# A change to a kernel

A Trainium2 kernel in Tile. Each change is traced through the code before it is run; then its result is given, and at the end why.

## The inputs

From the reference program:

~~~python
D_MODEL = 1024
BATCH = 1
SEQ = 256
DEPTH = 1
CHUNK = 64
Q_BLOCK = 128
HEAD_DIM = 64
D_MIX = D_MODEL
SB_HEADS = 8
SB_WIDTH = SB_HEADS * HEAD_DIM
RW_WIDTH = D_MIX - SB_WIDTH
RW_HEADS = RW_WIDTH // HEAD_DIM
DECAY_LORA = 64
AAA_LORA = 64
GATE_LORA = 128
RW_PROJ = 3 * RW_WIDTH + DECAY_LORA + AAA_LORA + GATE_LORA
PROJ_WIDTH = 3 * SB_WIDTH + RW_PROJ
D_FF = 2816
FFN_HALF = 0.5
RMS_EPS = 1e-6
LNX_EPS = 64e-5
GRID_W = 64
CTX_LEN = 256
EPS = 1e-6
N_HEADS = 8
HEAD_DIM_2 = D_MODEL // 16
QK_W = N_HEADS * 2 * HEAD_DIM_2
V_W = N_HEADS * 2 * HEAD_DIM_2
ATTN_SCALE = HEAD_DIM_2 ** -0.5
ROT_FREQS = HEAD_DIM_2 // 4
ROPE_BASE = 10000.0
LAMBDA_STD = 0.1
F_GROUPS = 4
F_GROUP_DIM = D_MODEL // 8
F_W = F_GROUPS * F_GROUP_DIM
Q_OFF = 0
K_OFF = Q_OFF + QK_W
V_OFF = K_OFF + QK_W
F_OFF = V_OFF + V_W
GA_OFF = F_OFF + F_W
GF_OFF = GA_OFF + D_MODEL
PROJ_W = GF_OFF + D_MODEL
N_GROUPS = 4
EXPERTS_PER_GROUP = 4
N_EXPERTS = N_GROUPS * EXPERTS_PER_GROUP
def setup_inputs(seed=0):
    out = dict(first_inputs(seed))
    for name, value in second_inputs(seed + 1).items():
        if name != "x":
            out[name + "_2"] = value
    return out
def setup_inputs(seed=0):
    import zlib
    import numpy as np
    out = dict(_drawn_inputs(seed))
    spreads = {}
    factors = {'sb_q_norm': 3.624,
     'sb_k_norm': 3.914,
     'rw_w2': 5.597,
     'rw_a0': 3.681,
     'rw_k_k': 4.615,
     'rw_k_a': 3.308,
     'rw_ln_w': 3.91,
     'rw_ln_b': 8.0,
     'norm_ffn2': 3.319,
     'b_mod_2': 3.524,
     'norm1_g_2': 8.0,
     'norm2_g_2': 6.545,
     'lam_q1_2': 64.0,
     'lam_k1_2': 64.0,
     'lam_q2_2': 5.192,
     'lam_k2_2': 4.702,
     'subln_g_2': 8.0,
     'b_router_group_2': 8.0,
     'b_router_expert_2': 8.0,
     'final_g_2': 8.106}
    for name, (base, spread) in spreads.items():
        noise = np.random.default_rng([zlib.crc32(name.encode()), seed]).standard_normal(out[name].shape)
        drawn = base * np.exp(spread * noise) if base else spread * noise
        out[name] = __import__('jax').numpy.asarray(drawn.astype(out[name].dtype))
    for name, factor in factors.items():
        out[name] = (out[name] * factor).astype(out[name].dtype)
    return out
~~~

## The kernel

This version passes the check below. Parts that the changes do not touch are left out, as marked.

~~~python
import itertools
import math
from contextlib import ExitStack
import numpy as np
import concourse.bass as bass
import concourse.tile as tile
from concourse import mybir
F32 = mybir.dt.float32
F32R = mybir.dt.float32r
I32 = mybir.dt.int32
AF = mybir.ActivationFunctionType
OP = mybir.AluOpType
# ... lines 13 to 17 left out
BIG = 1024.0
# ... lines 19 to 27 left out
def constants():
# ... lines 29 to 53 left out
    for nm, a in (("cn", np.cos(ang) / 16.0), ("sn", -np.sin(ang) / 16.0)):
        c[nm] = a.reshape(2, 128, 256).transpose(1, 0, 2).reshape(128, 512)
# ... lines 56 to 58 left out
    col = (np.arange(256) % 64).astype(np.float32)[:, None] * inv[None]
    cs = np.concatenate([np.cos(row), np.cos(row), np.cos(col), np.cos(col)], 1)
    sn = np.concatenate([-np.sin(row), np.sin(row), -np.sin(col), np.sin(col)], 1)
# ... lines 62 to 74 left out
CFG = dict(
    w={"c": 21.4, "z": 6.45, "t": 3.54, "x": 0.93, "u": 0.77, "p": 1.74, "q": 5.56, "e": 7, "a": 3.58,
       "v": 0.58, "o": 2.14, "g": 16.23, "m0": 0.93, "m": 4.02, "ss": 1.8, "prep": 20, "nt": 27.85, "c2": 1.01,
       "od": 1.94, "gp": 8.5, "gb": 1.04, "vx": 0.63, "vu": 0.93, "ot": 2.37, "lo": 0.49, "lm": 1.64,
       "xv": 0.31, "tf": 3.04},
    hp=100, hot={"r": 100, "c": 50, "w": 100, "a": 50},
    nm=17, m1=4,
    order=("sssssssssssssssssssssssssssssssssrrssssPrrrrrrrsrrrrrVrrrrrrrrrrrvvvvvvvvvvvvrvrvrvrvGarvrvvrvarrvrr"
           "rrrrrabbrrrrrrrbmCWrrrrmmaammabbbamaababbabrrmmambbrrarrmmarrbrampmbbpppaambmpppppaabbcwwwwbmwwwwbmw"
# ... lines 84 to 92 stand in the diff
def body(tc, I, out, dbg=None, stop=None, R=None):
    nc = tc.nc
    es = ExitStack()
    with es:
        try:
            _body(tc, nc, es, I, out, dbg or {}, stop, dict(CFG, **(R or {})))
        except Stop:
            pass
def _body(tc, nc, es, I, out, dbg, stop, R):
    pool = lambda name, bufs, **k: es.enter_context(tc.tile_pool(name=name, bufs=bufs, **k))
    cp = pool("cst", 1)
# ... lines 104 to 107 left out
    split = hs.enter_context(tc.tile_pool(name="split", bufs=1, reuse_waits="tile"))
    ph = ExitStack()
    es.enter_context(ph)
    PE, ACT, DVE, POOL = nc.tensor, nc.scalar, nc.vector, nc.gpsimd
    P = {"s": "", "tag": {"a": "s", "b": "s", "p": "r", "g": "r"}, "ps": 0, "n": 0, "n2": 0, "busy": False}
    gens, prio = {}, {}
    def phase(name):
        ph.close()
        P["pool"] = ph.enter_context(tc.tile_pool(name=name, bufs=1, reuse_waits="tile"))
        P["psum"] = ph.enter_context(tc.tile_pool(name="ps" + name, bufs=1, space=PSUM, reuse_waits="tile"))
# ... lines 118 to 120 left out
    def a4(name, dt=F32):
        return P["att"].tile([128, 1024], dt, name=name, tag="a4", bufs=R["att"]["4"])
    def a2(name, dt=F32):
        return P["att"].tile([128, 512], dt, name=name, tag="a2", bufs=R["att"]["2"])
    def alloc(kind, w, name, dt, tag=None):
        if kind == "2" and P.get("ffn2"):
            return a2(name, dt)
        t = (P["tag"].get(P["s"], P["s"]) if tag is None else tag) + kind
        if t not in P["b"]:
            t = kind
# ... lines 131 to 136 stand in the diff
        return alloc("1", 256, name, dt, tag)
    def sm(name, w=16):
        assert w <= 32
        return alloc("m", 32, name, F32, None)[:, :w]
    def pa(name):
        t = pp.tile([128, 512], F32, name=name, tag="A", bufs=4)
        return t
    def pc(name, t):
        t = P["psum"].tile([128, 1024], F32, name=name, tag=t, bufs=1)
# ... lines 146 to 150 left out
    def pc2(name, t=None):
        if t is None:
# ... lines 153 to 157 left out
        return [P["psum"].tile([128, 512], F32, name=name, tag=f"{t}{n}", bufs=1) for n in range(2)]
    def start(key, g, off=None):
        gens[key], prio[key] = g, None if off is None else tc.cur_priority + off
    def step(key, n=None):
        s0, p0 = P["s"], tc.cur_priority
        P["s"] = key
        if prio[key] is not None:
# ... lines 165 to 170 left out
    def f32(ap):
        return ap.bitcast(F32)
# ... lines 173 to 180 left out
    mm = PE.matmul
    def mm3(o, l, r, first, last):
        mm(o, l[0], r[0], start=first, stop=False)
        mm(o, l[0], r[1], start=False, stop=False)
        mm(o, l[1], r[0], start=False, stop=last)
    nraw = [0]
    def raw_tile():
        return st.tile([128, 2048], F32, name="raw", tag="raw", bufs=R["raw"])
# ... lines 189 to 191 left out
            raw = P["raw1"].tile([128, 2048], F32, name="rawa", tag="rawa", bufs=n[0])
# ... lines 193 to 200 left out
        raw = raw_tile()
# ... lines 202 to 206 left out
    def split_w(raw, i, sub=None, later=False):
        hi, lo = (split.tile([128, 1024], F32R, name=n, tag=n, bufs=R["hi"]) for n in ("hi", "lo"))
        r = raw[:, 1024 * i:1024 * i + 1024]
        with tc.high_priority(R["hp"] if P["ps"] else 1):
            ACT.activation(hi, r, AF.Copy)
            low = lambda: (sub or DVE).tensor_tensor(lo, r, f32(hi), op=OP.subtract)
            if not later:
                low()
        return hi, lo, low
    def picker(hl_, n):
        per = 1024 // n
        def w(k):
            s_ = slice(n * (k % per), n * (k % per) + n)
            return hl_[k // per][0][:, s_], hl_[k // per][1][:, s_]
        return w
    def chunk(src, nk, n):
        raw = load(src, nk, n)
        return picker([split_w(raw, i) for i in range(nk * n // 1024)], n)
    def cols(w, c0, n, k0=0, nk=8):
        return chunk(w[k0 * 128:(k0 + nk) * 128, c0:c0 + n], nk, n)
    def fm256(w, c0, h, l, nk=8, wk=None, ps=None):
        wk = wk() if wk else cols(w, c0, 256, 0, nk)
        ps = pa("pj") if ps is None else ps
        for f in range(2):
            for k in range(nk):
                wh, wl = wk(k)
# ... lines 233 to 238 stand in the diff
        P["busy"] = True
        wk = cols(w, c0, 256)
        ps = pa("pj")
        for f in range(2):
            for k in range(8):
                wh, wl = wk(k)
                s_ = slice(128 * f, 128 * f + 128)
                mm3(ps[:, 256 * f:256 * f + 256], (wh[:, s_], wl[:, s_]), (h(k), l(k)), k == 0, k == 7)
# ... lines 247 to 250 left out
    def proj_tm_steps(w, c0, h, l, ps):
        for kh in range(2):
# ... lines 253 to 255 left out
            wk = cols(w, c0, 512, 4 * kh, 4)
            for k in range(4):
                K = 4 * kh + k
                wh, wl = wk(k)
                for b in range(2):
                    s = slice(128 * b, 128 * b + 128)
                    mm(ps[b], h(K)[:, s], wh, start=K == 0, stop=False)
                    mm(ps[b], h(K)[:, s], wl, start=False, stop=False)
                    mm(ps[b], l(K)[:, s], wh, start=False, stop=K == 7)
# ... lines 265 to 298 left out
    def proj_tm(w, c0, h, l, ps, pre=None):
        for kh in range(2):
            wk = pre[kh]() if pre else cols(w, c0, 512, 4 * kh, 4)
            for k in range(4):
                K = 4 * kh + k
                wh, wl = wk(k)
# ... lines 305 to 310 left out
    def last3(wk, lh, ps, first, last):
        for b in range(len(ps)):
            for n in range(2):
                s_ = slice(512 * n, 512 * n + 512)
                for f in range(2):
                    wh, wl = wk(f)
                    mm3(ps[b][n], lh(f, b), (wh[:, s_], wl[:, s_]), first and f == 0, last and f == 1)
    def down256(w, j, lh, ps, first, last, by_block=False):
        wk = chunk(w[256 * j:256 * j + 256, :], 2, 1024)
# ... lines 320 to 322 left out
        for f, b in [(f, b) for f in range(2) for b in range(len(ps))]:
            wh, wl = wk(f)
            hh, ll = lh(f, b)
            for n in range(2):
                s_ = slice(512 * n, 512 * n + 512)
                mm(ps[b][n], hh, wh[:, s_], start=first and f == 0, stop=False)
                mm(ps[b][n], hh, wl[:, s_], start=False, stop=False)
            for n in range(2):
                s_ = slice(512 * n, 512 * n + 512)
                mm(ps[b][n], ll, wh[:, s_], start=False, stop=last and f == 1)
# ... lines 333 to 338 left out
    def run(g, n=None):
        k = 0
        while n is None or k < n:
# ... lines 342 to 347 left out
    c1 = cp.tile([128, CST1.shape[1]], F32, name="c1")
    vec = cp.tile([128, NV], F32, name="vec")
    C = lambda k: c1[:, OFF1[k][0]:OFF1[k][0] + OFF1[k][1]]
    V = lambda k, i=0, n=1: vec[:, VEC[k][0] + i:VEC[k][0] + i + n]
    x = []
    nc.sync.dma_start(vec, I["vecs"])
    for b in range(2):
        xb = cp.tile([128, D], F32, name=f"x{b}")
        nc.sync.dma_start(xb, I["x"][128 * b:128 * b + 128, :])
        x.append(xb)
    c1dma = lambda: nc.sync.dma_start(c1, I["cst1"])
    ones = cp.tile([128, 128], F32, name="ones")
    POOL.memset(ones, 1.0)
# ... lines 361 to 367 stand in the diff
    nones = cp.tile([128, 128], F32, name="nones")
    POOL.memset(nones, -1.0)
    tt = DVE.tensor_tensor
    top, bot = slice(0, 64), slice(64, 128)
    halves = (top, bot)
    def rsqrt(o, ss, scale, eps, n):
        ms = sm("ms", n)
        DVE.tensor_scalar(ms, ss, scale, eps, op0=OP.mult, op1=OP.add)
        POOL.tensor_tensor(o, ms, nhalf[:, :n], op=OP.pow)
    def mean_square(o, xb, scratch):
        ss, ms = sm("ss", 2), sm("ms", 1)
        for n in range(2):
            s_ = slice(512 * n, 512 * n + 512)
            ACT.activation(scratch[:, s_], xb[:, s_], AF.Square, scale=1.0 / 32, accum_out=ss[:, n:n + 1])
        POOL.tensor_scalar(ms, ss[:, 0:1], EPS, ss[:, 1:2], op0=OP.add, op1=OP.add)
        POOL.tensor_tensor(o, ms, nhalf[:, :1], op=OP.pow)
    def normed(xs, name):
        res, rss = [], []
        for b in range(2):
            xn, rs = t4(name), sm("rs", 1)
            mean_square(rs, xs[b], xn)
            res.append(xn)
            rss.append(rs)
        for b in range(2):
            for n in range(2):
# ... lines 393 to 410 stand in the diff
                PE.transpose(tslot(pss, k)[:, 128 * b:128 * b + 128], xn[b][:, 128 * k:128 * k + 128], ident)
        for k in range(8):
            src = tslot(pss, k)
            if bias is None:
                ACT.activation(h(k), src, AF.Copy, scale=sc(k))
                DVE.scalar_tensor_tensor(l(k), src, sc(k), f32(h(k)), op0=OP.mult, op1=OP.subtract)
            else:
                t = t1("tmod")
# ... lines 419 to 430 stand in the diff
        def square(b, n):
            ACT.activation(part(xn[b], n), part(xs[b], n), AF.Square, scale=1.0 / 32, accum_out=ss[b][:, n:n + 1])
        def rstd(b):
            ms = sm("ms", 1)
            POOL.tensor_scalar(ms, ss[b][:, 0:1], EPS, ss[b][:, 1:2], op0=OP.add, op1=OP.add)
            POOL.tensor_tensor(rs[b], ms, nhalf[:, :1], op=OP.pow)
        def scaled(b, n):
            DVE.tensor_scalar(part(xn[b], n), part(xs[b], n), rs[b], None, op0=OP.mult)
        def transposed(b):
            for k in range(8):
                PE.transpose(tslot(pss, k)[:, 128 * b:128 * b + 128], xn[b][:, 128 * k:128 * k + 128], ident)
        with tc.manual_schedule(engines={mybir.EngineType.Activation, mybir.EngineType.DVE, mybir.EngineType.Pool}):
            if evac is None:
                silu_c()
            raw, raw1 = load(src[0], nk, n, 2 if evac is None else 1), load(src[1], nk, n)
            ws = [None, None]
            for b in range(2):
                for m in range(2):
                    if evac:
                        evac(b, m)
                    if evac and (b, m) == R["f0"]:
                        ws[0] = split_w(raw, 0, None, True)
# ... lines 453 to 456 left out
            if ws[0] is None:
                ws[0] = split_w(raw, 0, None, True)
            ws[0][2]()
# ... lines 460 to 463 left out
            ts, lows = {}, []
            def low(k):
                if bias is None:
                    DVE.scalar_tensor_tensor(l(k), tslot(pss, k), sc(k), f32(h(k)), op0=OP.mult, op1=OP.subtract)
                else:
                    tt(l(k), ts[k], f32(h(k)), op=OP.subtract)
            for k in range(8):
                if k == fk:
                    ws[1] = split_w(raw, 1, POOL if R["fp"] else None)
                ps = tslot(pss, k)
                if bias is None:
                    ACT.activation(h(k), ps, AF.Copy, scale=sc(k))
                    low(k)
                else:
                    ts[k] = t1("tmod")
                    DVE.tensor_scalar(ts[k], ps, sc(k), bias(k), op0=OP.mult, op1=OP.add)
                    ACT.activation(h(k), ts[k], AF.Copy)
                    if k:
                        low(k - 1)
# ... lines 483 to 497 stand in the diff
        pend = None
        def down(j, hT, order=False):
            s_ = lambda f, b: slice(256 * f + 128 * b, 256 * f + 128 * b + 128)
            down256(wd, j, lambda f, b: (hT[0][:, s_(f, b)], hT[1][:, s_(f, b)]), acc, j == 0, j == nch - 1, order)
# ... lines 502 to 515 stand in the diff
            yield
        down(*pend, True)
        def add(b, n):
            o = xs[b][:, 512 * n:512 * n + 512]
            DVE.scalar_tensor_tensor(o, acc[b][n], 0.5, o, op0=OP.mult, op1=OP.add)
        M["evac"] = add
        yield
    SC = cp.tile([128, 8, 32], F32, name="SC")
    def silu_c():
        POOL.memset(SC, 0.0)
        for r, nm in ((0, "c"), (1, "cc")):
            ACT.activation(SC[:, :, r], V(nm, 0, 8), AF.Silu)
    modF = cp.tile([128, 3, 4, 4, 2], F32, name="modF")
    sh2p, sc2p, n2p = (cp.tile([128, 8], F32, name=n) for n in ("sh2p", "sc2p", "n2p"))
    mrow, mods, M = {}, {}, {}
    def mod_split(c):
        t = t2("brow")
        nc.sync.dma_start(t, bass.AP(tensor=I["brow"].tensor, offset=I["brow"].offset + 2048 * (c - 1),
                                     ap=[[512, 4], [0, 32], [1, 512]]))
        tt(t, t, mrow[c], op=OP.add)
        h_, l_ = t2("mh", F32R), t2("ml", F32R)
        split2(h_, l_, t)
# ... lines 538 to 547 left out
    def mod_bcast(hl_, j):
        pg, q = pa("gbp"), slice(32 * j, 32 * j + 1)
# ... lines 550 to 552 left out
    w2i = I["w_in_2"]
    col = lambda t: (lambda k: t[:, k:k + 1])
# ... lines 555 to 571 left out
    def modulation():
        mrs = [cp.tile([128, 512], F32, name=f"modr{i}") for i in range(2)]
        for c in range(3):
            mr = mrs[c % 2]
            for kh in range(2):
                ps = pa("modp")
                for k in range(4 * kh, 4 * kh + 4):
                    wm = loaded.pop((c, k), None)
                    if wm is None:
                        todo.remove((c, k))
                        raw = st.tile([128, 2048], F32, name="raw", tag="raw", bufs=R["raw"])
# ... lines 583 to 600 left out
            if c == 0:
                for r, p in ((0, ""), (1, "c")):
                    modv(p + "sh1", 0, r)
                    modv(p + "sc1", 1, r, "g1n")
            yield
        modv("sh2", 3, 0)
        modv("sc2", 4, 0, "g2n")
        yield
# ... lines 609 to 615 stand in the diff
            ss = sm("ssc", 1)
            ACT.activation(K4[b], K4[2 + b], AF.Square, accum_out=ss)
            rsqrt(rs[:, b:b + 1], ss, 1.0 / D, EPS, 1)
            DVE.tensor_scalar(K4[2 + b], K4[2 + b], rs[:, b:b + 1], None, op0=OP.mult)
        yield wait("c")
        for kp in range(4):
# ... lines 622 to 627 left out
            for kk in range(2):
                k = 2 * kp + kk
                t = t1("tmod")
                DVE.tensor_scalar(t, ps[:, 256 * kk:256 * kk + 256], mods["csc1"][:, k:k + 1], mods["csh1"][:, k:k + 1],
                                  op0=OP.mult, op1=OP.add)
                ACT.activation(h(k), t, AF.Copy)
                tt(l(k), t, f32(h(k)), op=OP.subtract)
            yield 0.5
        yield wait("c2")
        for i in range(4):
            ps = yield from fm256_steps(w2i, 1024 + 256 * i, h, l)
# ... lines 639 to 645 stand in the diff
            ACT.activation(K4[2 + b][:, 512 * n:512 * n + 512], ps[b], AF.Copy)
    start("m", modulation())
    KcT, Vc = K4[0:2], K4[2:4]
    phase("ffn")
    gain = lambda k: (lambda i: V(k, i))
    pre = lead(x, [I[n][:, 0:256] for n in ("ffn1_gate", "ffn1_up")], 8, 256, gain("n1"), fk=2)
    for i, _ in enumerate(swiglu(x, gain("n1"), I["ffn1_gate"], I["ffn1_up"], I["ffn1_down"], pre)):
# ... lines 653 to 659 stand in the diff
    psq = {c: fm256(I["w_in"], c, M["hT"], M["lT"], 8, w) for c, w in zip(FIRST, (w0, w1))}
    phase("mid")
    win = I["w_in"]
    v16 = lambda t, i: t[:, 512 * i:512 * i + 512].rearrange("p (n t) -> p n t", t=64)
    v8 = lambda t: t.rearrange("p (n t) -> p n t", t=128)
    h8 = lambda t: t.rearrange("p (h v) -> p h v", h=8)
    bc = lambda t: t[:, :, None].to_broadcast([128, 8, 64])
    c32 = lambda t: t.rearrange("p (n t) -> p n t", t=32)
    omu = cp.tile([128, 14], F32, name="omu")
    DVE.tensor_scalar(omu, V("mu", 0, 14), -1.0, 1.0, op0=OP.mult, op1=OP.add)
    def shift_mix(ps, xo, mu0):
        uom = [(ps[:, 256 * j:256 * j + 256], xo[:, 256 * j:256 * j + 256], mu0 + j) for j in range(2)]
        for u, o, m in uom:
            ACT.activation(o, u, AF.Copy, scale=omu[:, m:m + 1])
# ... lines 674 to 677 left out
    def win256(c):
        return psq[c] if c in psq else (yield from fm256_steps(win, c, M["hT"], M["lT"]))
    def proj4(c0, mu0, name, xo=None):
        xo = xo or t4(name)
        for i in range(2):
            ps = yield from win256(c0 + 256 * i)
            shift_mix(ps, xo[:, 512 * i:512 * i + 512], mu0 + 2 * i)
        M[name] = xo
        done()
    def rwkv():
        hT, lT = M["hT"], M["lT"]
        w2a = t2("w2a")
        nc.sync.dma_start(w2a[0:64], I["rw_w2"])
        nc.sync.dma_start(w2a[64:128], I["rw_a2"])
        xW = t2("xW")
        ps = yield from win256(3072)
# ... lines 694 to 701 left out
        sw, av = t4("sw"), t4("av")
# ... lines 703 to 722 left out
        for i in range(2):
            ps = pa("ssp")
            s_ = slice(512 * i, 512 * i + 512)
# ... lines 726 to 731 left out
        DVE.tensor_tensor_scan(cs, E1, sw, 0.0, op0=OP.mult, op1=OP.add)
        tt(sw, cs, sw, op=OP.subtract)
        ACT.activation(sq, sq, AF.Ln)
        ACT.activation(sq, sq, AF.Exp, scale=-0.5)
        ACT.activation(sw, sw, AF.Exp, scale=-KAP)
        ACT.activation(E1, cs, AF.Exp, scale=-KAP)
        ACT.activation(cs, cs, AF.Exp, scale=KAP)
        E2, E3 = cs, sw
        tt(kk, kk, sq, op=OP.mult)
# ... lines 741 to 746 left out
        tt(kf, kf, xK, op=OP.mult)
        tt(av, kk, av, op=OP.mult)
# ... lines 749 to 812 left out
        ps = pa("zp")
# ... lines 814 to 817 left out
        ps = pa("tp")
# ... lines 819 to 821 left out
        tt(T2, Tm, ps, op=OP.add)
# ... lines 823 to 870 left out
        for c in range(4):
# ... lines 872 to 882 left out
            pu = pa("pu")
# ... lines 884 to 892 left out
            if c < 3:
# ... lines 894 to 900 left out
                if c:
                    SP = t1("SP")
                    e1 = e1v[:, :, c:c + 1].to_broadcast([128, 4, 64])
# ... lines 904 to 936 left out
            DVE.scalar_tensor_tensor(kf[:, s], xR[:, s], V("rk", j), kf[:, s], op0=OP.mult, op1=OP.mult)
# ... lines 938 to 1030 left out
    def sb_attention():
        hT, lT = M["hT"], M["lT"]
        qk = []
        for c0 in (0, 512):
# ... lines 1035 to 1043 left out
        vs = t4("vs")
# ... lines 1045 to 1047 left out
        for q in qk:
            sq = t4("sq")
            ACT.activation(sq, q, AF.Square)
            for i in range(2):
                ps = pa("ssp")
                s_ = slice(512 * i, 512 * i + 512)
# ... lines 1054 to 1060 left out
        for q, sq, gain, scale in zip(qk, sqs, ("sbq", "sbk"), (0.125, 1.0)):
# ... lines 1062 to 1071 left out
        (qT, kT), vs, osb = M["sb"]
# ... lines 1073 to 1129 left out
    def rows_tm(w, h, l, ps, js=range(4)):
# ... lines 1131 to 1133 left out
    def rows_steps(w, h, l, ps, js):
        for j in js:
# ... lines 1136 to 1138 left out
            wk = chunk(w[256 * j:256 * j + 256, :], 2, 1024)
            for b in range(2):
                for n in range(2):
                    s_ = slice(512 * n, 512 * n + 512)
                    for f in range(2):
                        wh, wl = wk(f)
                        hl = [t(2 * j + f)[:, 128 * b:128 * b + 128] for t in (h, l)]
# ... lines 1146 to 1148 left out
    def mix_out():
        acc = M["acc"] = [None, None]
        for grp in range(2):
# ... lines 1152 to 1169 left out
            if grp == 0:
                for k in range(4):
                    for b in range(2):
                        s_, sc = pss[b][:, 128 * k:128 * k + 128], V("sbo", k)
# ... lines 1174 to 1181 left out
            yield from rows_steps(I["w_out"], kv(h), kv(l), acc, range(2 * grp, 2 * grp + 2))
    P["ps"] = 1
    P["free"] = ["C", "D"]
    def mod_steps():
        yield wait("m0")
        for _ in range(R["nm"]):
# ... lines 1188 to 1203 left out
    phase("blk")
    att = ExitStack()
    es.enter_context(att)
    P["att"] = att.enter_context(tc.tile_pool(name="att", bufs=1, side="right", reuse_waits="tile"))
    P["ffn2"] = True
    for i, _ in enumerate(swiglu(x, lambda k: V("n2", k), I["ffn2_gate"], I["ffn2_up"], I["ffn2_down"])):
        if i == 0:
            run(context_values(1))
        if i > 1 and i % 2 and todo:
# ... lines 1213 to 1219 stand in the diff
    run(gens["m"])
    lams = t1("lams")[0:1]
    nc.sync.dma_start(lams, I["lams"])
    l2 = sm("l2", 2)[0:1]
    lv = lams.rearrange("p (a b d) -> p a b d", a=2, b=2)
    lpp = t1("lpp")[0:1, 0:128].rearrange("p (a d) -> p a d", a=2)
    tt(lpp, lv[:, :, 0, :], lv[:, :, 1, :], op=OP.mult)
    DVE.tensor_reduce(l2, lpp, axis=AX.X, op=OP.add)
    ACT.activation(l2, l2, AF.Exp)
    nl = sm("nl", 1)[0:1]
    tt(nl, l2[:, 1:2], l2[:, 0:1], op=OP.subtract)
    DVE.tensor_scalar(nl, nl, LAM_INIT, None, op0=OP.subtract)
    ps = pa("nlp")
    mm(ps[:, 0:1], ones[0:1, :], nl, start=True, stop=True)
    nlam = cp.tile([128, 1], F32, name="nlam")
    DVE.tensor_copy(nlam, ps[:, 0:1])
    cA, cB = t4("cA"), a2("cB")
    nc.sync.dma_start(cA, I["cst2"][:, 0:1024])
    nc.sync.dma_start(cB, I["cst2"][:, 1024:1536])
# ... lines 1239 to 1248 left out
        tt(o, o, t, op=OP.add)
    QT, KlT, Vl = [], [], []
    def qk_proj(c0, dst, scale, w0=None):
        pend = None
        def tr(ro):
            q = a4("qk2T")
            for jj in range(2):
# ... lines 1256 to 1260 left out
                ACT.activation(q[:, 512 * jj:512 * jj + 512], pt, AF.Copy, scale=scale)
            dst.append(q)
        for n in range(2):
            ps = pc2("qkp")
            yield from proj_tm(w2i, c0 + 512 * n, hT, lT, ps, None if n else w0)
# ... lines 1266 to 1275 left out
    def v_proj():
        Vl.extend([a4("Vl") for _ in range(2)])
        for n in range(2):
            ps = pc2("vlp")
            yield from proj_tm(w2i, 2048 + 512 * n, hT, lT, ps)
            for b in range(2):
                ACT.activation(Vl[b][:, 512 * n:512 * n + 512], ps[b], AF.Copy)
    gk, gq = qk_proj(1024, KlT, 1.0, w0), qk_proj(0, QT, 0.125)
    gv = v_proj()
    run(gk, 5)
    run(gq, 1)
    run(gk)
    run(gq, 4)
# ... lines 1289 to 1295 stand in the diff
    def side_bank():
        side_n[0] += 1
        return P["psum"].tile([128, 512], F32, name="pj", tag=f"D{side_n[0] % 2}", bufs=1)
    sub = sm("sub", 1)
    DVE.tensor_scalar(sub, V("subln"), 1.0 - LAM_INIT, None, op0=OP.mult)
    sq8, ss8, aT_ = t1("sq8")[:, 0:128], [sm("ss8", 8) for _ in range(2)], []
    def attention():
        pav = {}
        def front(h, qb):
            p, ss = [], sm("sse", 2)
            sc = [pa("scp") for _ in range(2)]
            for n, kT in enumerate((KcT, KlT)):
                for ps, half in zip(sc, halves):
                    mm(ps[:, 256 * n:256 * n + 256], tl(QT, h)[half, 128 * qb:128 * qb + 128], tl(kT, h)[half],
                       start=True, stop=True)
            for i, ps in enumerate(sc):
                mx = sm("mx", 1)
                DVE.tensor_reduce(mx, ps, axis=AX.X, op=OP.max, negate=True)
                e = a2("pe")
                ACT.activation(e, ps, AF.Exp, bias=mx, accum_out=ss[:, i:i + 1])
                p.append(e)
            rc, cf = sm("rc", 2), sm("cf", 1)
            DVE.reciprocal(rc, ss)
# ... lines 1319 to 1321 left out
        def back(h, qb, a, rc):
# ... lines 1323 to 1326 left out
            pt = pa("aT")
            for kb in range(4):
                PE.transpose(pt[:, 128 * kb:128 * kb + 128], a[:, 128 * kb:128 * kb + 128], ident)
            aT = a2("aT")
            ACT.activation(aT, pt, AF.Copy)
            hv = slice(128 * (h % 4), 128 * (h % 4) + 128)
            for kb in range(4):
                mm(pav[qb][:, hv], aT[:, 128 * kb:128 * kb + 128], vsrc(kb, h), start=kb == 0, stop=kb == 3)
            o = heads[qb][:, 128 * h:128 * h + 128]
            DVE.tensor_scalar(o, pav[qb][:, hv], rc[:, 0:1], None, op0=OP.mult)
            ACT.activation(sq8, o, AF.Square, accum_out=ss8[qb][:, h:h + 1])
        def norm(n):
            for b in range(2):
                rs = sm("rs8", 4)
                rsqrt(rs, ss8[b][:, 4 * n:4 * n + 4], 1.0 / 128, EPS, 4)
                hv = heads[b][:, 512 * n:512 * n + 512].rearrange("p (h d) -> p h d", h=4)
                tt(hv, hv, rs[:, :, None].to_broadcast([128, 4, 128]), op=OP.mult)
        def turn(n):
            ps = [side_bank() for _ in range(2)]
            for b in range(2):
# ... lines 1347 to 1353 stand in the diff
                DVE.scalar_tensor_tensor(l_[:, o], src, sub, f32(h_[:, o]), op0=OP.mult, op1=OP.subtract)
            aT_.append((h_, l_))
        prev = None
        for h in range(8):
            for qb in range(2):
                cur = (h, qb) + front(h, qb)
# ... lines 1360 to 1368 left out
        back(*prev)
        norm(1)
        for i in (2, 3):
            gate_a(i)
        turn(1)
    rows = lambda n: bass.AP(tensor=I[n].tensor, offset=I[n].offset, ap=[[0, 128], [1, I[n].shape[1]]])
# ... lines 1375 to 1381 stand in the diff
            ACT.activation(fT[:, 512 * i:512 * i + 512], fm256(w2i, 3072 + 256 * i, hT, lT, ps=side_bank()), AF.Copy)
            yield
        AB = [t4("AB") for _ in range(2)]
        for b in range(2):
            for gg in range(2):
                ps = pa("fft")
# ... lines 1388 to 1391 left out
                ACT.activation(AB[b][:, 512 * gg:512 * gg + 512], ps, AF.Copy)
            yield
        for gg in range(2):
# ... lines 1395 to 1402 left out
            s_ = slice(512 * gg, 512 * gg + 512)
            split2(foh[:, s_], fol[:, s_], ps)
            yield
        fo = (lambda k: foh[:, 256 * k:256 * k + 256]), (lambda k: fol[:, 256 * k:256 * k + 256])
        for i in range(4):
            sg = t2("sg")
            ACT.activation(sg, fm256(w2i, 4608 + 256 * i, hT, lT, ps=side_bank()), AF.Tanh, scale=0.5)
            yield
            pF = fm256(I["w_four_out_2"], 256 * i, fo[0], fo[1], 4, ps=side_bank())
            gated(yF[i // 2][:, 512 * (i % 2):512 * (i % 2) + 512], sg, pF)
# ... lines 1413 to 1422 left out
    def router():
        nc.sync.dma_start(wr[:, :, 0:4], I["w_router_group_2"].rearrange("(k p) n -> p k n", p=128))
        nc.sync.dma_start(wr[:, :, 4:20], I["w_router_expert_2"].rearrange("(k p) n -> p k n", p=128))
        nc.sync.dma_start(rbias, rows("rb"))
        nc.sync.dma_start(n2p.rearrange("p (h j) -> p h j", h=2),
                          bass.AP(tensor=I["n2row"].tensor, offset=I["n2row"].offset, ap=[[4, 128], [512, 2], [1, 4]]))
        DVE.tensor_copy(ltr[:, 0:128], C("lt"))
        DVE.tensor_copy(ltr[:, 128:256], ones)
        shw, shs = t1("shw")[:, 0:160].rearrange("p (k n) -> p k n", k=8), sm("shs", 20)
        b8 = lambda t: t[:, :, None].to_broadcast([128, 8, 20])
        tt(shw, wr, b8(sh2), op=OP.mult)
        DVE.tensor_reduce(shs, shw.rearrange("p k n -> p n k"), axis=AX.X, op=OP.add)
        tt(wr, wr, b8(sc2), op=OP.mult)
        ps = pa("rbp")
# ... lines 1437 to 1439 left out
    for i in itertools.count():
# ... lines 1441 to 1445 left out
        if i == R["mi"]:
            mhl = [mod_split(c) for c in (1, 2)]
            onesr = t1("onesr", F32R)[:, 0:128]
            ACT.activation(onesr, ones, AF.Copy)
    run(gf_)
    att.close()
    P["raw1"] = es.enter_context(tc.tile_pool(name="raw1", bufs=1, side="right", reuse_waits="tile"))
    g1b, g2b = K4[1], K4[3]
    part = lambda t, n: t[:, 512 * n:512 * n + 512]
    for n in range(2):
# ... lines 1456 to 1462 stand in the diff
        ya = t2("ya")
        gated(ya, sga[i // 2][:, s_], pA)
        tt(ya, ya, yF[i // 2][:, s_], op=OP.add)
        for f in range(2):
            k, yf = 2 * i + f, ya[:, 256 * f:256 * f + 256]
            ACT.activation(yh(k), yf, AF.Copy, scale=0.5)
            DVE.scalar_tensor_tensor(yl(k), yf, 0.5, f32(yh(k)), op0=OP.mult, op1=OP.subtract)
    acc = [pc2("acc") for _ in range(2)]
    rows_tm(I["w_out_2"], yh, yl, acc)
    L, rsx = cp.tile([128, 2, 20], F32, name="L"), cp.tile([128, 2], F32, name="rsx")
    xnh, xnl, xT = H[0:2], H[2:4], [t4("xT") for _ in range(2)]
# ... lines 1474 to 1476 left out
    def x_add(b):
        ss, ms = sm("ss", 2), sm("ms", 1)
# ... lines 1479 to 1483 left out
        POOL.tensor_scalar(ms, ss[:, 0:1], EPS, ss[:, 1:2], op0=OP.add, op1=OP.add)
        POOL.tensor_tensor(rsx[:, b:b + 1], ms, nhalf[:, :1], op=OP.pow)
# ... lines 1486 to 1508 left out
    rk, sel = cp.tile([128, 2, 5, 4], F32, name="rk"), cp.tile([128, 2, 4], F32, name="sel")
    m16 = cp.tile([128, 2, 16], F32R, name="m16")
    by4 = lambda t: t.rearrange("p b (g e) -> p b g e", g=4)
# ... lines 1512 to 1517 left out
        tt(gt, vj, vi, op=OP.is_gt)
        tt(eq, vj, vi, op=OP.is_equal)
        tt(eq, eq, tri, op=OP.mult)
        tt(gt, gt, eq, op=OP.add)
# ... lines 1522 to 1538 left out
    P["raw2"] = hs.enter_context(tc.tile_pool(name="raw2", bufs=1, reuse_waits="tile"))
    mp = phase("moe")
    def s3(name, n=4):
        return sm(name, 2 * n).rearrange("p (b n) -> p b n", b=2)
    b4 = lambda t, n=4: t[:, :, None].to_broadcast([128, 2, n])
    g4 = lambda t: t[:, :, :, None].to_broadcast([128, 2, 4, 4])
    e4 = lambda t: t[:, :, None, :].to_broadcast([128, 2, 4, 4])
    big = lambda name, dt=F32: mp.tile([128, 2, 16], dt, name=name, tag=name, bufs=1)
    pr = pa("rank")
    mm(pr[:, 0:16], ltr[:, 0:128], m16[:, 0, :], start=True, stop=True)
    mm(pr[:, 16:32], ltr[:, 128:256], m16[:, 0, :], start=True, stop=False)
    mm(pr[:, 16:32], ltr[:, 0:128], m16[:, 1, :], start=False, stop=True)
    oh = [alloc("oh", 1024, "oh", F32R, "") for _ in range(2)]
    def one_hot(b, e0, n):
        tt(oh[b].rearrange("p (e s) -> p e s", e=16)[:, e0:e0 + n],
           C("iota")[:, None, 0:64].to_broadcast([128, n, 64]),
           pr[:, 16 * b + e0:16 * b + e0 + n, None].to_broadcast([128, n, 64]), op=OP.is_equal)
    for b in range(2):
# ... lines 1557 to 1607 stand in the diff
    novi = mp.tile([1, 1], I32, name="novi", tag="novi", bufs=1)
    xe, hps, yaccs, hTs, backs = {}, {}, {}, {}, {}
    experts = (I["w_exp_gate_2"], I["w_exp_up_2"], I["w_exp_down_2"])
    def gather(p):
        t = alloc("xe", 2048, "xe", F32, "")
        for u in range(2):
            xe[p + u] = lambda k, u=u: t[:, 256 * k + 128 * u:256 * k + 128 * u + 128]
        for k in range(8):
            if k % 2 == 0:
                ps = pa("gat")
            o, s_ = ps[:, 256 * (k % 2):256 * (k % 2) + 256], slice(128 * k, 128 * k + 128)
            for i, w in enumerate((xnh, xnl)):
                for b in range(2):
                    mm(o, w[b][:, s_], oh[b][:, 128 * p:128 * p + 256], start=i + b == 0, stop=i + b == 2)
# ... lines 1622 to 1624 left out
    def places():
        ps = pa("gsl")
        for p in range(8):
            o = ps[:, 4 * p:4 * p + 4].rearrange("p (h i) -> p h i", h=2)
            for b in range(2):
                mm(o, oh[b][:, 128 * p:128 * p + 128], ghl[:, b, :, 2 * (p % 2):2 * (p % 2) + 2], start=b == 0, stop=b == 1)
        v = ps[:, 0:32].rearrange("p (q h i) -> p q h i", h=2, i=2)
        for u, s_ in enumerate(halves):
            DVE.tensor_copy(gsl[s_], v[s_, :, 0, u])
            tt(gsl[s_], gsl[s_], v[s_, :, 1, u], op=OP.add)
        DVE.tensor_reduce(ovs, ov, axis=AX.X, op=OP.add)
# ... lines 1636 to 1641 left out
        ps = pa("oht")
# ... lines 1643 to 1654 left out
        for h, raw in enumerate(raws):
# ... lines 1656 to 1659 left out
        ps = pa("pg")
# ... lines 1661 to 1664 left out
        ps = pa("pu")
# ... lines 1666 to 1668 left out
        ps = pa("eT")
# ... lines 1670 to 1697 left out
    def overflow():
# ... lines 1699 to 1703 left out
        with tc.If(nov > 0):
            e_ = mybir.EngineType
            with tc.manual_schedule(engines={e_.PE, e_.DVE, e_.Activation, e_.Pool, e_.SP}):
                for b in range(2):
                    t, xT = t4("yf"), t4("yh")
# ... lines 1709 to 1715 left out
                    for e in range(16):
                        hp = part(t4("hp"), 0)
                        for i in range(2):
                            ps = pa("pg")
# ... lines 1720 to 1723 left out
                            if i:
                                DVE.scalar_tensor_tensor(hp, ps, gov[:, b, e:e + 1], hp, op0=OP.mult, op1=OP.mult)
                            else:
                                ACT.activation(hp, ps, AF.Silu)
                        hT = hidden_T(hp, part(t4("hT"), 0))
                        for f in range(4):
                            raw = some(experts[2][e][256 * (f // 2):256 * (f // 2) + 256], 2, f % 2, 1)
                            for n in range(2):
                                mm(acc[n], hT[:, 128 * f:128 * f + 128], part(raw, n), start=e + f == 0, stop=e == 15 and f == 3)
                    t = t4("yf")
                    for n in range(2):
# ... lines 1735 to 1740 stand in the diff
        for p in range(8):
            gate(p)
            if p:
                down(p - 1)
                add = scatter(p - 1)
            else:
# ... lines 1747 to 1753 left out
            hTs[p] = hidden_T(hps[p], alloc("h", 512, "hT", F32, ""))
# ... lines 1755 to 1759 left out
    xn, sq = [t4("xn") for _ in range(2)], t4("sq")
    rs, ss = [sm("rs", 1) for _ in range(2)], [sm("ss", 2) for _ in range(2)]
    for n in range(2):
        for b in range(2):
            ACT.activation(part(sq, n), part(x[b], n), AF.Square, scale=1.0 / 32, accum_out=ss[b][:, n:n + 1])
            if not (b and n):
                tt(part(xn[b], n), part(x[b], n), part(fg, n), op=OP.mult)
    for b in range(2):
        ms = sm("ms", 1)
        POOL.tensor_scalar(ms, ss[b][:, 0:1], EPS, ss[b][:, 1:2], op0=OP.add, op1=OP.add)
        POOL.tensor_tensor(rs[b], ms, nhalf[:, :1], op=OP.pow)
# ... lines 1771 to 1818 left out
~~~

## The check

Each version is built for the chip and then run in the instruction-level simulator with its race detector on. The run must end, and the outputs must be finite and agree with the reference within bounds. A version can fail by a data race, a semaphore race, a deadlock, NaN or inf, wrong values, a read of memory that it has not written, or a refusal by the build. The simulator fills memory that was never written with NaN and refuses most reads of bytes that still belong to an earlier tile. Tile gives a tile its slot at its first write; tiles of one tag take their slots in the order in which the code first writes them, while other ready work may be reordered; a deadlock over slots is found when the kernel is built. The race detector takes semaphore waits and drains, with what follows from them, as order. Queue order serves between TensorE's matmuls and transposes, except in the row-tile case below; on another engine it does not order a compute instruction's write after an earlier compute instruction's read, whatever the distance. It also counts as data races, when nothing orders them, two engines on one PSUM bank and 32-partition quadrant, reads included; two matmuls from different row tiles of one tiling mode into one bank and quadrant; and two Pool instructions in which different Q7 cores both read or both write the same 16 partitions, the cores being counted from each operand's start partition. A wait on an engine's compute instruction covers its earlier compute instructions. Most reads of SBUF or PSUM bytes last written under another tensor's name are refused, padding included.

## Change 1, to the kernel above

~~~diff
--- before.py
+++ after.py
@@ -84,9 +84,9 @@
            "wwwmmmmccwwwwrrmmcccwwCwWmmcrrccccrrmccrrrrrcmmcmmccrgggrmmrrrmcrrccccrrgrrccrrcmrrrrcmcgwrrcGcrrrcr"
            "ccrcrcgrmccrcccgccccwwccccccccccccwwwwwwwwwwwwwwwwwww"),
     raw=4, hi=3, fp=1, f0=(1, 0), mi=13, ri=5, hn=(9, 11),
-    ffn={"4": 16, "2": 11, "1": 2, "m": 12},
+    ffn={"4": 16, "2": 11, "1": 6, "m": 12},
     mid={"r4": 9, "r2": 6, "r1": 7, "rm": 16, "v4": 3, "s4": 6, "sm": 6, "gm": 4, "m2": 2, "mm": 2, "pm": 4, "cm": 4, "c1": 2},
-    blk={"4": 9, "2": 5, "1": 7, "m": 25}, att={"4": 6, "2": 9},
+    blk={"8": 2, "4": 5, "2": 5, "1": 7, "m": 25}, att={"4": 6, "2": 9},
     moe={"4": 4, "xe": 2, "oh": 2, "h": 3, "1": 2, "m": 16}, raws=(5, 4, 4))
 class Stop(Exception):
     pass
@@ -131,6 +131,8 @@
         return P["pool"].tile([128, w], dt, name=name, tag="k" + t, bufs=P["b"][t])
     def t4(name, dt=F32, tag=None):
         return alloc("4", 1024, name, dt, tag)
+    def t8(name, dt=F32):
+        return alloc("8", 2048, name, dt, "")
     def t2(name, dt=F32, tag=None):
         return alloc("2", 512, name, dt, tag)
     def t1(name, dt=F32, tag=None):
@@ -233,6 +235,19 @@
                 s_ = slice(128 * f, 128 * f + 128)
                 mm3(ps[:, 256 * f:256 * f + 256], (wh[:, s_], wl[:, s_]), (h(k), l(k)), k == 0, k == nk - 1)
         return ps
+    def fm128s(w, c0, hl2, wk=None):
+        wk = wk() if wk else cols(w, c0, 256, 0, 8)
+        for f in range(2):
+            ps, s_ = pa("pj"), slice(128 * f, 128 * f + 128)
+            for k in range(8):
+                wh, wl = wk(k)
+                high = lambda: mm(ps, wh[:, s_], hl2(k), start=k == 0, stop=k == 7)
+                if k < 7:
+                    high()
+                mm(ps[:, 0:256], wl[:, s_], hl2.h(k), start=False, stop=False)
+                if k == 7:
+                    high()
+            yield ps[:, 0:256], ps[:, 256:512]
     def fm256_steps(w, c0, h, l):
         while P["busy"]:
             yield True
@@ -361,7 +376,8 @@
     ident = cp.tile([128, 128], F32, name="ident")
     POOL.affine_select(out=ident, in_=ones, pattern=[[1, 128]], compare_op=OP.is_equal, fill=0.0, base=0,
                        channel_multiplier=-1)
-    H = [cp.tile([128, 1024], F32R, name=f"H{i}") for i in range(4)]
+    H8 = cp.tile([128, 4096], F32R, name="H")
+    H = [H8[:, 1024 * i:1024 * i + 1024] for i in range(4)]
     K4 = [cp.tile([128, 1024], F32, name=f"K{i}") for i in range(4)]
     nhalf = cp.tile([128, 32], F32, name="nhalf")
     POOL.memset(nhalf, -0.5)
@@ -393,18 +409,23 @@
                 s_ = slice(512 * n, 512 * n + 512)
                 DVE.tensor_scalar(res[b][:, s_], xs[b][:, s_], rss[b], None, op0=OP.mult)
         return res
+    def both(ts):
+        n = 8 // len(ts)
+        vs = [t.rearrange("p (s k n) -> p s k n", s=2, n=256) for t in ts]
+        return lambda k: vs[k // n][:, :, k % n]
     def hl(name, tag=None):
         if tag == "H":
-            h, l = H[0:2], H[2:4]
+            h, l, hl2 = H[0:2], H[2:4], both([H8])
         else:
-            h = [t4(name + "h", F32R, tag) for _ in range(2)]
-            l = [t4(name + "l", F32R, tag) for _ in range(2)]
+            ts = [t8(name, F32R) for _ in range(2)]
+            (h, l), hl2 = zip(*[(t[:, 0:1024], t[:, 1024:2048]) for t in ts]), both(ts)
         v = lambda ts: (lambda k: ts[k // 4][:, 256 * (k % 4):256 * (k % 4) + 256])
-        return v(h), v(l)
+        hl2.h, hl2.l = v(h), v(l)
+        return hl2.h, hl2.l, hl2
     def tslot(pss, k):
         return pss[(0, 2, 1, 3)[k % 4]][:, 256 * (k // 4):256 * (k // 4) + 256]
     def trans_split(xn, sc, bias, name, tag=None):
-        h, l = hl(name, tag)
+        h, l, hl2 = hl(name, tag)
         pss = pc2("trp") + pc2("trp")
         for b in range(2):
             for k in range(8):
@@ -419,12 +440,12 @@
                 DVE.tensor_scalar(t, src, sc(k), bias(k), op0=OP.mult, op1=OP.add)
                 ACT.activation(h(k), t, AF.Copy)
                 tt(l(k), t, f32(h(k)), op=OP.subtract)
-        return h, l
+        return h, l, hl2
     def split2(dh, dl, src):
         ACT.activation(dh, src, AF.Copy)
         tt(dl, src, f32(dh), op=OP.subtract)
     def lead(xs, src, nk, n, sc, bias=None, evac=None, fk=0):
-        h, l = hl("", "H")
+        h, l, hl2 = hl("", "H")
         xn, rs = [t4("xn") for _ in range(2)], [sm("rs", 1) for _ in range(2)]
         pss, ss = pc2("trp") + pc2("trp"), [sm("ss", 2) for _ in range(2)]
         part = lambda t, n: t[:, 512 * n:512 * n + 512]
@@ -483,15 +504,15 @@
             if bias is not None:
                 low(7)
             ws1 = split_w(raw1, 0)
-        return h, l, lambda: picker(ws, n), lambda: picker([ws1, split_w(raw1, 1)], n)
+        return h, l, hl2, lambda: picker(ws, n), lambda: picker([ws1, split_w(raw1, 1)], n)
     def swiglu(xs, g, wg, wu, wd, pre=None):
         if pre:
-            h, l, w0, w1 = pre
+            h, l, hl2, w0, w1 = pre
             yield
         else:
             xn = normed(xs, "xn")
             yield
-            h, l = trans_split(xn, g, None, "hT")
+            h, l, hl2 = trans_split(xn, g, None, "hT")
             w0 = w1 = None
         acc = [pc2("acc") for _ in range(2)]
         nch = FF // 256
@@ -502,14 +523,21 @@
         for j in range(nch):
             if j == 2 and c1dma:
                 c1dma()
-            pg = fm256(wg, 256 * j, h, l, 8, w0)
-            pu = fm256(wu, 256 * j, h, l, 8, w1)
-            w0 = w1 = None
             hp = t2("hp")
             hT = (t2("hTh", F32R), t2("hTl", F32R))
-            ACT.activation(hp, pg, AF.Silu)
-            tt(hp, hp, pu, op=OP.mult)
-            split2(hT[0], hT[1], hp)
+            sides = slice(0, 256), slice(256, 512)
+            for s_, (a, b) in zip(sides, fm128s(wg, 256 * j, hl2, w0)):
+                t = t1("gs")
+                ACT.activation(t, a, AF.Copy)
+                tt(t, t, b, op=OP.add)
+                ACT.activation(hp[:, s_], t, AF.Silu)
+            for s_, (a, b) in zip(sides, fm128s(wu, 256 * j, hl2, w1)):
+                t, o = t1("us"), hp[:, s_]
+                ACT.activation(t, a, AF.Copy)
+                tt(t, t, b, op=OP.add)
+                tt(o, o, t, op=OP.mult)
+                split2(hT[0][:, s_], hT[1][:, s_], o)
+            w0 = w1 = None
             if pend:
                 down(*pend)
             pend = (j, hT)
@@ -609,7 +637,7 @@
     def context_steps():
         while M.get("h", 0) < 7 or M.get("bkt", 0) < 2 or "csc1" not in mods:
             yield True
-        h, l = hl("", "H")
+        h, l, hl2 = hl("", "H")
         rs = sm("rsc", 2)
         for b in range(2):
             nc.gpsimd.dma_start(K4[2 + b], I["ctx_2"][128 * b:128 * b + 128, :])
@@ -639,7 +667,7 @@
             ACT.activation(K4[i // 2][:, 512 * (i % 2):512 * (i % 2) + 512], ps, AF.Copy)
         yield from context_values(0)
     def context_values(n):
-        h, l = hl("", "H")
+        h, l, _ = hl("", "H")
         ps = [pa("vcp") for _ in range(2)]
         yield from proj_tm_steps(w2i, 2048 + 512 * n, h, l, ps)
         for b in range(2):
@@ -653,7 +681,7 @@
         if i > 1 and i % 2 and len(loaded) < R["m1"]:
             mod_load()
     FIRST = (0, 256)
-    M["hT"], M["lT"], w0, w1 = lead(x, [I["w_in"][:, c:c + 256] for c in FIRST], 8, 256, gain("nm"), None, M["evac"])
+    M["hT"], M["lT"], M["hl"], w0, w1 = lead(x, [I["w_in"][:, c:c + 256] for c in FIRST], 8, 256, gain("nm"), None, M["evac"])
     for b in range(2):
         dump(f"x1_{b}", x[b])
     run(gens["m"], R["m1"])
@@ -1213,7 +1241,7 @@
             mod_load()
     P["ffn2"] = False
     sc1, sh1 = mods["sc1"], mods["sh1"]
-    hT, lT, *w0 = lead(x, [w2i[512 * i:512 * i + 512, 1024:1536] for i in range(2)], 4, 512, col(sc1), col(sh1), M["evac"])
+    hT, lT, hl2, *w0 = lead(x, [w2i[512 * i:512 * i + 512, 1024:1536] for i in range(2)], 4, 512, col(sc1), col(sh1), M["evac"])
     M.clear()
     for b in range(2):
         dump(f"x3_{b}", x[b])
@@ -1289,7 +1317,8 @@
     run(gv, 1)
     run(gq)
     run(gv)
-    heads = [t4("heads") for _ in range(2)]
+    two = lambda t: [t[:, 0:1024], t[:, 1024:2048]]
+    heads = two(t8("heads"))
     tl = lambda t, h: t[h // 4][:, 256 * (h % 4):256 * (h % 4) + 256]
     vsrc = lambda kb, h: (Vc[kb] if kb < 2 else Vl[kb - 2])[:, 128 * h:128 * h + 128]
     side_n = [0]
@@ -1347,7 +1376,7 @@
                 for k in range(4):
                     o = 256 * (k // 2) + 128 * b
                     PE.transpose(ps[k % 2][:, o:o + 128], heads[b][:, 512 * n + 128 * k:512 * n + 128 * k + 128], ident)
-            h_, l_ = t4("aTh", F32R), t4("aTl", F32R)
+            h_, l_ = two(t8("aT", F32R)) if n else (t4("aTh", F32R), t4("aTl", F32R))
             for k in range(4):
                 src, o = ps[k % 2][:, 256 * (k // 2):256 * (k // 2) + 256], slice(256 * k, 256 * k + 256)
                 ACT.activation(h_[:, o], src, AF.Copy, scale=sub)
@@ -1375,7 +1404,7 @@
     gated = lambda o, t, v: DVE.scalar_tensor_tensor(o, t, 1.0, v, op0=OP.add, op1=OP.mult)
     foh, fol = t4("foh", F32R), t4("fol", F32R)
     sga = [t4("sga") for _ in range(2)]
-    yF = [t4("yF") for _ in range(2)]
+    yF = two(t8("yF"))
     def fourier():
         fT = t4("fT")
         for i in range(2):
@@ -1456,7 +1485,7 @@
         ACT.activation(part(g1b, n), mod_bcast(mhl[0], n), AF.Copy)
         ACT.activation(part(g2b, n), mod_bcast(mhl[1], 2 + n), AF.Copy)
     aTh, aTl = (lambda k, n=n: aT_[k // 4][n][:, 256 * (k % 4):256 * (k % 4) + 256] for n in range(2))
-    yh, yl = hl("y2", "H")
+    yh, yl, _ = hl("y2", "H")
     for i in range(4):
         pA = fm256(I["w_attn_out_2"], 256 * i, aTh, aTl)
         s_ = slice(512 * (i % 2), 512 * (i % 2) + 512)
@@ -1557,51 +1586,6 @@
         one_hot(b, 0, 4)
     pr16 = big("pr16")
     DVE.tensor_copy(pr16, pr[:, 0:32].rearrange("p (b n) -> p b n", b=2))
-    pt_ = POOL.tensor_tensor
-    def fold(v, name, op, r=None):
-        a, r = sm(name + "a", 4), sm(name + "f", 2) if r is None else r
-        av = a.rearrange("p (b n) -> p b n", b=2)
-        pt_(av, v[:, :, 0:2], v[:, :, 2:4], op=op)
-        pt_(r[:, :, None], av[:, :, 0:1], av[:, :, 1:2], op=op)
-        return r
-    def chosen(v, name):
-        a, r = big(name + "a"), s3(name)
-        a = by4(a)
-        pt_(a, v, g4(sel), op=OP.mult)
-        pt_(a[:, :, 0:2], a[:, :, 0:2], a[:, :, 2:4], op=OP.add)
-        pt_(r, a[:, :, 0], a[:, :, 1], op=OP.add)
-        return r
-    gl = L[:, :, 0:4]
-    leg, rke = chosen(by4(L[:, :, 4:20]), "leg"), chosen(rk[:, :, 1:5], "rke")
-    e1_, e2_ = s3("e1"), s3("e2")
-    for i, e in enumerate((e1_, e2_)):
-        POOL.tensor_scalar(e, rke, float(i), None, op0=OP.is_equal)
-    ed, tg, td = sm("ed", 10), s3("tg"), s3("td")
-    ex, dd = ed[:, 0:8].rearrange("p (b n) -> p b n", b=2), ed[:, 8:10]
-    pt_(tg, gl, sel, op=OP.mult)
-    gm = fold(tg, "gm", OP.add)
-    pt_(td, e2_, e1_, op=OP.subtract)
-    pt_(td, td, leg, op=OP.mult)
-    fold(td, "d", OP.add, dd)
-    pt_(ex, gl, b4(gm), op=OP.subtract)
-    ACT.activation(ed, ed, AF.Exp)
-    wg = fold(ex, "wg", OP.add)
-    den = sm("den", 2)
-    POOL.tensor_scalar(den, dd, 1.0, None, op0=OP.add)
-    pt_(den, den, wg, op=OP.mult)
-    DVE.reciprocal(den, den)
-    pt_(dd, dd, den, op=OP.mult)
-    gates, g2_ = s3("gates"), s3("g2")
-    pt_(gates, e1_, b4(den), op=OP.mult)
-    pt_(g2_, e2_, b4(dd), op=OP.mult)
-    pt_(gates, gates, g2_, op=OP.add)
-    ghl = mp.tile([128, 2, 2, 4], F32R, name="ghl", tag="ghl", bufs=1)
-    POOL.tensor_copy(ghl[:, :, 0], gates)
-    pt_(ghl[:, :, 1], gates, f32(ghl[:, :, 0]), op=OP.subtract)
-    gov, ov, ovs = big("gov"), big("ov"), sm("ovs", 2)
-    POOL.tensor_scalar(ov, pr16, 64.0 - BIG, None, op0=OP.is_ge)
-    pt_(ov, ov, f32(m16), op=OP.mult)
-    pt_(by4(gov), by4(ov), e4(gates), op=OP.mult)
     fg = K4[2]
     nc.gpsimd.dma_start(fg, bass.AP(tensor=I["final_g_2"].tensor, offset=I["final_g_2"].offset, ap=[[0, 128], [1, D]]))
     gsl = sm("gsl", 8)
@@ -1735,6 +1719,51 @@
                         tt(part(t, n), acc[n], part(g2b, n), op=OP.mult)
                         tt(part(x[b], n), part(x[b], n), part(t, n), op=OP.add)
     gather(0)
+    pt_ = POOL.tensor_tensor
+    def fold(v, name, op, r=None):
+        a, r = sm(name + "a", 4), sm(name + "f", 2) if r is None else r
+        av = a.rearrange("p (b n) -> p b n", b=2)
+        pt_(av, v[:, :, 0:2], v[:, :, 2:4], op=op)
+        pt_(r[:, :, None], av[:, :, 0:1], av[:, :, 1:2], op=op)
+        return r
+    def chosen(v, name):
+        a, r = big(name + "a"), s3(name)
+        a = by4(a)
+        pt_(a, v, g4(sel), op=OP.mult)
+        pt_(a[:, :, 0:2], a[:, :, 0:2], a[:, :, 2:4], op=OP.add)
+        pt_(r, a[:, :, 0], a[:, :, 1], op=OP.add)
+        return r
+    gl = L[:, :, 0:4]
+    leg, rke = chosen(by4(L[:, :, 4:20]), "leg"), chosen(rk[:, :, 1:5], "rke")
+    e1_, e2_ = s3("e1"), s3("e2")
+    for i, e in enumerate((e1_, e2_)):
+        POOL.tensor_scalar(e, rke, float(i), None, op0=OP.is_equal)
+    ed, tg, td = sm("ed", 10), s3("tg"), s3("td")
+    ex, dd = ed[:, 0:8].rearrange("p (b n) -> p b n", b=2), ed[:, 8:10]
+    pt_(tg, gl, sel, op=OP.mult)
+    gm = fold(tg, "gm", OP.add)
+    pt_(td, e2_, e1_, op=OP.subtract)
+    pt_(td, td, leg, op=OP.mult)
+    fold(td, "d", OP.add, dd)
+    pt_(ex, gl, b4(gm), op=OP.subtract)
+    ACT.activation(ed, ed, AF.Exp)
+    wg = fold(ex, "wg", OP.add)
+    den = sm("den", 2)
+    POOL.tensor_scalar(den, dd, 1.0, None, op0=OP.add)
+    pt_(den, den, wg, op=OP.mult)
+    DVE.reciprocal(den, den)
+    pt_(dd, dd, den, op=OP.mult)
+    gates, g2_ = s3("gates"), s3("g2")
+    pt_(gates, e1_, b4(den), op=OP.mult)
+    pt_(g2_, e2_, b4(dd), op=OP.mult)
+    pt_(gates, gates, g2_, op=OP.add)
+    ghl = mp.tile([128, 2, 2, 4], F32R, name="ghl", tag="ghl", bufs=1)
+    POOL.tensor_copy(ghl[:, :, 0], gates)
+    pt_(ghl[:, :, 1], gates, f32(ghl[:, :, 0]), op=OP.subtract)
+    gov, ov, ovs = big("gov"), big("ov"), sm("ovs", 2)
+    POOL.tensor_scalar(ov, pr16, 64.0 - BIG, None, op0=OP.is_ge)
+    pt_(ov, ov, f32(m16), op=OP.mult)
+    pt_(by4(gov), by4(ov), e4(gates), op=OP.mult)
     route.__exit__(None, None, None)
     with tc.manual_schedule(engines={mybir.EngineType.PE}):
         add = None
~~~

### Trace

**Step 1. Inventory.**
- CFG: `ffn["1"]` goes from 2 to 6 (+4 KiB per partition). `blk["4"]` goes from 9 to 5, and `blk["8"]=2` is new.
- `t8`: a 2048-wide tile, tag `k8`.
- `fm128s`: a generator taking one `pa` bank (tag A, 4 bufs) per 128 output rows.
- `H`: four tiles become slices of one `H8` [128,4096].
- `both`/`hl`/`trans_split`/`lead`: a third result `hl2`.
- `swiglu`: gate and up products per half, new `t1` tiles `gs`, `us`.
- `context_steps`, `context_values`, the `M["hT"]` line, the `*w0` line and `yh, yl`: unpacking only.
- `heads`, the second `aT` and `yF` move from tag 4 to tag 8.
- The Pool gate block moves from before `fg` to after `gather(0)`.

**Step 2. Index algebra of `hl2`.** For `H8`, `n = 8 // 1 = 8`, and the view `(s k n)` with s=2, n=256 gives k=8. `hl2(0)` covers columns 0..255 and 2048..2303. `h(0)` is H[0] 0..255 and `l(0)` is H[2] 0..255, which is column 2048. For k=5, `h(5)` is H[1] at 256, column 1280; the view gives 5·256 = 1280, and l sits at 3328. For k=7 the columns are 1792 and 3840, ending at 4096. For `t8` pairs n=4: k=5 picks tile 1, s=0 at 256 and s=1 at 1280, and `t[:, 1024:2048]` is the low half. `zip(*[...])` yields exactly two tuples, so the unpack holds. Partition stays dim 0, and the later step of 2048 or 1024 elements remains inside the tensor's row.

**Step 3. Matmul group in `fm128s`.** At k=0, `mm(ps, wh, hl2(0), start=True)` writes all 512 columns, which is one full 2 KiB bank as the Trainium skill's PSUM page permits. Then `mm(ps[:, 0:256], wl, h(0), start=False)` adds where the bits are now set. k=3 repeats high then low. At k=7 the low product is issued first, then `high()` with `stop=True` over 512 columns. `high` is called within the iteration that defines it, so its closure sees the right `wh` and `k`. No second start hits the bank inside the group. The result is a = wh·h + wl·h and b = wh·l, whose sum equals the former `mm3`. The output is [128,512] and the moving operand [128,2,256]: counts agree at 512. The Trainium skill does not say whether a builder compares ranks; each operand carries its own pattern. This remains a small doubt.

**Step 4. Does `zip` lose or over-run work?** `zip(sides, fm128s(...))` draws from `sides` first. Trips: (0:256, f=0), (256:512, f=1), then `sides` is exhausted and the generator is left after its last yield, with nothing remaining to issue. `w0` is called inside the first `next`, before `w0 = w1 = None`; `w1` likewise. Output rows of f=0 belong to columns 0..255 of `hp`, matching `down`'s `256 * f + 128 * b`.

**Step 5. PSUM bank sharing by ACT and DVE.** `ACT.activation(t, a, Copy)` reads the bank, and `tt(t, t, b)` reads the same bank on DVE. Could they overlap? DVE needs `t`, which ACT writes, so a semaphore wait separates them. DVE has a single PSUM input here. The next user of that bank waits for its release. Four banks are taken per j (two gate, two up), and each is released by its own ACT/DVE pair, neither of which needs a later bank. No slot cycle arises.

**Step 6. Split tiles, hi=3.** At j=0, `ws` holds two and `ws1` a third. `split_w(raw1, 1)` needs a fourth, waiting for the first: it is last read at f=1, k=3 of the gate product, which comes earlier in code. The gate product reads only the first two tiles and does not need the fourth, which keeps this wait satisfiable.

**Step 7. `t1` slots.** With `P["s"]` empty the tag is `k1`: 6 in ffn, 7 in blk. Per j four tiles live briefly: `gs` dies at Silu, `us` at the multiply. `us` holds no slot across a wait on a later tile, and `gs` does so only where its Silu first writes `hp`. Space: the ffn tags printed sum to 64+22+6+1.5 = 93.5 KiB; the mid tags sum to about 101 KiB. The widths of the constants are in omitted lines, so the total cannot be formed. blk is unchanged: 9·4 = 36 against 5·4 + 2·8 = 36 KiB.

**Step 8. Tag 8 in blk.** First-write order: two `hT` tiles of ffn2, then `heads`, `yF`, `aT`. `heads` and `yF` take the slots of the ffn2 pair, whose readers are all matmuls of the finished FFN. `aT` is first written in `turn(1)`, after the transposes that are the last printed reads of `heads`, so `heads` frees its slot with no dependence on `aT`. Had `turn(0)` used `t8`, `heads` would still be live; the code uses `t4` when `n` is 0. If `yF` came after `aT`, it would take the slot `heads` gave up. No cycle in either order.

**Step 9. Tag 4 in blk with 5 slots.** ffn2 needs `xn` ×2, and the later `lead` needs two more. Then comes `cA`. In the Fourier part `cA`, `fT`, `AB`×2 make four, and `fT` dies once both `AB` exist. `foh`, `fol` bring it to cA+2+2 = 5 if `cA` is still needed. Later `foh`, `fol`, `aTh`, `aTl` and sga[0] again make 5. The question is sga[1]: `gate_a(2)` and `gate_a(3)` run after `norm(1)`, and it would be a sixth tile if `foh` were live. Fourier has 2+2+2 steps plus at least one or two for each of four trips, about 10 to 14, against 16 attention blocks. So it plausibly finishes first. The pacing lines 1360 to 1368 and 1441 to 1445 are left out, as is the body of `gate_a`. The printed lines show no excess.

**Step 10. `H8` as one tensor.** `xnh, xnl = H[0:2], H[2:4]`, the context projection and `yh/yl` go through the slices. All are written and read under the one name `H`, so there is no cross-name read. If tracking were coarser than bytes, it would only add waits in code order. ffn2 uses its `t8` pair, so `context_values(1)` still finds the context halves in `H`.

**Step 11. Unpack sites.** `swiglu` takes five from `lead`, the `M` line five, and the `*w0` line leaves a list of two, as `w0` is used in `pre[kh]()`. All printed `hl(` calls take three. Any caller in omitted lines cannot be judged.

**Step 12. Moved gate block.** Who reads `ghl`, `ov`, `gov`, `ovs` and `gates` between the old and new place? Printed: only `places` and `overflow`, both function bodies called later. `gather(0)` reads `oh` columns 0..255, which is experts 0..3, written by `one_hot(b, 0, 4)` just before. It does not read gates. The block reads `L`, `rk`, `sel`, `m16` and `pr16`, all SBUF and written earlier, so Pool never touches PSUM. `gsl` is requested earlier but first written in `places`, still after the block. The number of `sm` tiles is unchanged at 16 slots. `route.__exit__` still follows.

**Step 13. Weighing.** No fault has been followed to failure. The riskiest new access is the 512-column matmul with the two-segment moving operand, closed by `rearrange("p (s k n) -> p s k n", s=2, n=256)` and the low-first order at k=7. Remaining risk lies in slot pacing of tag 4 in blk (deadlock) and unseen space in ffn. The forecast is a pass.

Verdict before the run: it passes the check (chance of passing: 77 in 100).

### Result

The version passed the check. It also gave the right result on a Trainium2 chip.

## Why change 1 passed

A near version deadlocked:

~~~text
DeadlockException: Deadlock detected!
Tile aTl_8063 (needed by I-8065, InstTensorScalarPtr from kernel.py::1383) is waiting for a slot of tag 'k4' of pool 'blk' (bufs=5); all of that tag's slots are held by aTh_7526, aTh_8062, aTl_7527, sga_6659, sga_6660.
Tile hi_8164 (needed by I-8166, InstActivation from kernel.py::213) is waiting for a slot of tag 'hi' (without tag= or offset=, a tile's tag is its name) of pool 'split' (bufs=3); all of that tag's slots are held by hi_8094, hi_8098, hi_8160.
[cut]
~~~

From that version to this one:

~~~diff
--- before.py
+++ after.py
@@ -1377,5 +1377,5 @@
                     o = 256 * (k // 2) + 128 * b
                     PE.transpose(ps[k % 2][:, o:o + 128], heads[b][:, 512 * n + 128 * k:512 * n + 128 * k + 128], ident)
-            h_, l_ = t4("aTh", F32R), t4("aTl", F32R)
+            h_, l_ = two(t8("aT", F32R)) if n else (t4("aTh", F32R), t4("aTl", F32R))
             for k in range(4):
                 src, o = ps[k % 2][:, 256 * (k // 2):256 * (k // 2) + 256], slice(256 * k, 256 * k + 256)
~~~

The place most easily broken is tag `k4` in `blk`, cut from 9 slots to 5 in the same space (9·4 = 5·4 + 2·8 = 36 KiB). At `turn(1)` four of its tiles are still needed: `aTh` and `aTl` of `turn(0)`, and two `sga`. The near version asked for two more, six in all. Its message lists exactly this: `aTl_8063` waits while `aTh_7526`, `aTl_7527`, `sga_6659`, `sga_6660` and its own partner `aTh_8062` hold all five. No holder can leave. `fm256(I["w_attn_out_2"], 256 * i, aTh, aTl)` reads both pairs, including the unwritten `aTl`, and `sga` is last read by `gated(ya, sga[i // 2][:, s_], pA)`, which needs that product. The `hi` line is likely downstream, weights split for the stalled product.

The only differing line, `two(t8("aT", F32R)) if n else (...)`, takes the second pair from `k8`. There `yF` stays live, but `heads` has its last printed reads in the `PE.transpose` calls just before, so its slot frees without needing `aT`. The 9 slots of the original kernel covered these six and the two `yF` tiles, which were then on the same tag. The rule, from the message and the check text: a tile gets its slot at first write, and a wait whose holders need the waiting tile is refused at build.

The trace in hindsight. Step 8 decided it: `aT` is first written after the last printed reads of `heads`, and `turn(0)` stays on `t4`. One remark in it is false but harmless: the readers of the ffn2 `hT` pair are not all matmuls, since `DVE.scalar_tensor_tensor(l(k), src, sc(k), f32(h(k)), ...)` reads the high half too, before the FFN's products end. Step 9 is incomplete: it weighed `foh` against the second `sga`, but never counted `turn(1)` on tag 4, where two old `aT` tiles, two `sga` and two new ones would make six against 5. It closed on a guess about pacing ("plausibly finishes first"), with `gate_a` and the stepping lines left out; the pass settles that. Step 13 named the two-segment moving operand as the riskiest access and listed tag 4 in `blk` only as remaining risk, while the near version broke on that tag's slots. The pass also settles the operand doubt of step 3, the unformed space total of step 7 and the unseen `hl(` callers of step 11.

To carry over. When a change cuts a tag's slots and moves some tiles to a new tag, count at each late request the tiles still to be read, and check that the slot it takes is freed by reads that do not depend on the requested tile.
